# A change to a kernel

A Trainium2 kernel in Tile for eight cores. Each change is traced through the code before it is run; then its result is given, and at the end why.

## The inputs

From the reference program:

~~~python
D_MODEL = 1024
BATCH = 1
SEQ = 1024
DEPTH = 1
HEAD_DIM = 64
ROPE_THETA = 10000.0
NORM_EPS = 1e-6
NEG_INF = -1e30
BIG = 1e4
NSA_HEADS = 8
NSA_KV_HEADS = 2
NSA_GROUP = NSA_HEADS // NSA_KV_HEADS
CMP_BLOCK = 32
CMP_STRIDE = 16
CMP_HIDDEN = 256
SLC_BLOCK = 64
SLC_TOPN = 8
SLC_LOCAL = 2
WINDOW = 512
NSA_QCHUNK = 64
DSA_HEADS = 8
IDX_HEADS = 4
IDX_DIM = 64
DSA_TOPK_MAX = 256
DSA_QCHUNK = 128
D_FF = -(-8 * D_MODEL // (3 * 256)) * 256
IN_SPLIT = (
    NSA_HEADS * HEAD_DIM,
    NSA_KV_HEADS * HEAD_DIM,
    NSA_KV_HEADS * HEAD_DIM,
    NSA_KV_HEADS * HEAD_DIM,
    NSA_KV_HEADS * HEAD_DIM,
    NSA_KV_HEADS * HEAD_DIM,
    NSA_KV_HEADS * HEAD_DIM,
    3 * NSA_HEADS,
    DSA_HEADS * HEAD_DIM,
    HEAD_DIM,
    HEAD_DIM,
    IDX_HEADS * IDX_DIM,
    IDX_DIM,
    IDX_HEADS,
    2 * D_MODEL,
)
D_IN = sum(IN_SPLIT)
kernel_name = 'hybrid_nsa_dsa_gated_block'
_drawn_inputs = setup_float32
def setup_float32(seed: int = 0) -> dict:
    key = jax.random.key(0)
    ks = jax.random.split(key, 17)
    f32 = jnp.float32
    def w(k, shape, fan_in):
        return jax.random.normal(k, shape, f32) * fan_in ** -0.5
    def gain(k, shape):
        return 1.0 + 0.05 * jax.random.normal(k, shape, f32)
    return {
        'x': jax.random.normal(ks[0], (BATCH, SEQ, D_MODEL), f32),
        'norm_mix': gain(ks[1], (DEPTH, D_MODEL)),
        'w_in': w(ks[2], (DEPTH, D_MODEL, D_IN), D_MODEL),
        'cmp_pos_k': 0.1 * jax.random.normal(ks[3], (DEPTH, CMP_BLOCK, HEAD_DIM), f32),
        'cmp_w1_k': w(ks[4], (DEPTH, CMP_BLOCK * HEAD_DIM, CMP_HIDDEN), CMP_BLOCK * HEAD_DIM),
        'cmp_w2_k': w(ks[5], (DEPTH, CMP_HIDDEN, HEAD_DIM), CMP_HIDDEN),
        'cmp_pos_v': 0.1 * jax.random.normal(ks[6], (DEPTH, CMP_BLOCK, HEAD_DIM), f32),
        'cmp_w1_v': w(ks[7], (DEPTH, CMP_BLOCK * HEAD_DIM, CMP_HIDDEN), CMP_BLOCK * HEAD_DIM),
        'cmp_w2_v': w(ks[8], (DEPTH, CMP_HIDDEN, HEAD_DIM), CMP_HIDDEN),
        'w_branch_nsa': w(ks[9], (DEPTH, NSA_HEADS * HEAD_DIM, D_MODEL), NSA_HEADS * HEAD_DIM),
        'w_branch_dsa': w(ks[10], (DEPTH, DSA_HEADS * HEAD_DIM, D_MODEL), DSA_HEADS * HEAD_DIM),
        'w_out': w(ks[11], (DEPTH, D_MODEL, D_MODEL), D_MODEL),
        'norm_ffn': gain(ks[12], (DEPTH, D_MODEL)),
        'w_gate': w(ks[13], (DEPTH, D_MODEL, D_FF), D_MODEL),
        'w_up': w(ks[14], (DEPTH, D_MODEL, D_FF), D_MODEL),
        'w_down': w(ks[15], (DEPTH, D_FF, D_MODEL), D_FF),
        'norm_final': gain(ks[16], (D_MODEL,)),
    }
def setup_float32(seed=0):
    import zlib
    import numpy as np
    out = dict(_drawn_inputs(seed))
    spreads = {}
    factors = {'norm_mix': 3.323, 'cmp_pos_k': 8.0, 'cmp_pos_v': 3.856, 'norm_ffn': 3.703}
    for name, (base, spread) in spreads.items():
        noise = np.random.default_rng([zlib.crc32(name.encode()), seed]).standard_normal(out[name].shape)
        drawn = base * np.exp(spread * noise) if base else spread * noise
        out[name] = __import__('jax').numpy.asarray(drawn.astype(out[name].dtype))
    for name, factor in factors.items():
        out[name] = (out[name] * factor).astype(out[name].dtype)
    return out
def setup_inputs():
    return {k: jnp.asarray(v).astype(jnp.bfloat16) for k, v in setup_float32(0).items()}
~~~

## The kernel

This version passes the check below. Parts that the changes do not touch are left out, as marked.

~~~python
import ml_dtypes
import numpy as np
from concourse import bass, mybir
from concourse.libnrt import PhysicalAddress, get_dma_mask_from_physical
from concourse.replica_groups import logical_to_physical_core_id
F32 = mybir.dt.float32
F16 = mybir.dt.float16
BF = mybir.dt.bfloat16
U16 = mybir.dt.uint16
I32 = mybir.dt.int32
AF = mybir.ActivationFunctionType
OP = mybir.AluOpType
AX = mybir.AxisListType
NEG = -30000.0
S = 1024
TOPK = 256
def input_shard_spec():
    return {}
def _tables():
    half = 32
    inv = (10000.0 ** (-np.arange(half, dtype=np.float32) / half)).astype(np.float32)
    ang = np.arange(S, dtype=np.float32)[:, None] * inv[None, :]
# ... lines 23 to 36 left out
    hmr = np.tile((np.arange(4)[None, :] == (np.arange(128) // 32)[:, None]).astype(np.float32), (8, 1))
    io8 = np.tile(np.arange(1, 9, dtype=np.float32)[None, :], (1024, 1))
# ... lines 39 to 66 left out
def kernel(tc, ins, outs):
# ... lines 68 to 79 left out
    P_ = tc.tile_pool(name="persist", bufs=1)
    W_ = tc.tile_pool(name="wts", bufs=9)
    PS_ = tc.tile_pool(name="ps", bufs=1, space=bass.MemoryType.PSUM)
    AT = tc.tile_pool(name="att", bufs=1, side="right")
    with P_ as sb, W_ as wp, PS_ as ps:
        at = AT.__enter__()
        EP = tc.tile_pool(name="early", bufs=1)
# ... lines 87 to 90 left out
        def wload(view, shape, wp=wp):
            t = wp.tile([128, 4096], BF, name="w", tag="w")
            n = shape[0] * shape[1]
            v = t[:, 0:n].rearrange("p (k c) -> p k c", k=shape[0])
            hk = shape[0] // 2
            for a, b in ((0, hk), (hk, shape[0])):
                d = sp.dma_start(out=v[:, a:b, :], in_=view[:, a:b, :])
                if len(wq) >= 2:
                    tc.add_manual_dep(d.ins, wq[-2].ins.name, dep, reason="pace")
                wq.append(d)
            return v
        def big(name="big"):
            return ps.tile([128, 1024], F32, name=name, tag="big", bufs=2)
        def bank(name="st"):
            return ps.tile([128, 512], F32, name=name, tag="st", bufs=3)
        def trb(shape, dt=F16, name="tr"):
            return ps.tile(shape, dt, name=name, tag="st", bufs=3)
        def bc(ap, axis, shape):
            return ap.unsqueeze(axis).to_broadcast(shape)
        xk = tp.tile([128, 1024], BF, name="xk", tag="a1")
        xq = sb.tile([128, 1024], BF, name="xq")
        sp.dma_start(out=xk[:], in_=x[bass.ds(pid * 128, 128), :])
        gmix = tp.tile([128, 1024], BF, name="gmix", tag="a2")
# ... lines 114 to 116 left out
        c16 = sb.tile([128, 896], F16, name="c16")
        sp.dma_start(out=c16[:], in_=d_c16[:, :])
        csk = tp.tile([128, 96], F32, name="csk")
        sp.dma_start(out=csk[:], in_=d_cs[bass.ds(pid * 128, 128), :])
        small = sb.tile([128, 205], F32, name="small")
        cneg = at.tile([128, 1024], F16, name="cneg")
        r2 = at.tile([128, 8, 640], F16, name="r2")
        qall = at.tile([128, 6, 512], F16, name="qall")
        qtail = at.tile([128, 2, 256], F16, name="qtail")
# ... lines 126 to 135 left out
        eps = sb.tile([128, 1], F32, name="eps")
        pool.memset(eps[:], 1e-6)
        warm0 = sb.tile([128, 1], F32, name="warm0")
        act.activation(out=warm0[:], in_=eps[:], func=AF.Sqrt)
        def wcols(a, b):
            return w_in.rearrange("(k p) c -> p k c", p=128)[:, :, a:b]
# ... lines 142 to 153 left out
        for c in range(2):
            sp.dma_start(out=qtail[64:128, c, :], in_=d_qst[:, 512:768])
        wG = [wload(wcols(2268 + 512 * c, 2268 + 512 * (c + 1)), (8, 512)) for c in range(4)]
        wbr = [wload(ins[n][0].rearrange("(k p) c -> p k c", p=128), (4, 1024)) for n in ("w_branch_nsa", "w_branch_dsa")]
        wo_v = ins["w_out"][0].rearrange("(k p) c -> p k c", p=128)
        wo = [wload(wo_v[:, 4 * a:4 * a + 4, :], (4, 1024)) for a in range(2)]
        w2 = tp.tile([128, 2, 2, 64], BF, name="w2")
        post = tp.tile([128, 2, 16], BF, name="post")
# ... lines 162 to 165 left out
        def rsqrt_(ss, tag, newton):
            y = tp.tile([128, 4], F32, name="rs_y", tag=tag + "y")
            act.activation(out=y[:, 0:1], in_=ss, func=AF.Sqrt, scale=1.0 / 1024, bias=eps[:, 0:1])
            dve.reciprocal(out=y[:, 1:2], in_=y[:, 0:1])
            if not newton:
                return y[:, 1:2]
            v = tp.tile([128, 1], F32, name="rs_v", tag=tag + "v")
            dve.tensor_scalar(out=v[:], in0=ss, scalar1=1.0 / 1024, scalar2=1e-6, op0=OP.mult, op1=OP.add)
            dve.scalar_tensor_tensor(out=y[:, 2:3], in0=y[:, 1:2], scalar=v[:, 0:1], in1=y[:, 1:2], op0=OP.mult, op1=OP.mult)
            dve.tensor_scalar(out=y[:, 2:3], in0=y[:, 2:3], scalar1=-0.5, scalar2=1.5, op0=OP.mult, op1=OP.add)
            dve.tensor_tensor(out=y[:, 3:4], in0=y[:, 2:3], in1=y[:, 1:2], op=OP.mult)
            return y[:, 3:4]
        def mm(out, terms, first=True, last=True):
            n = len(terms)
            for i, (l, r_) in enumerate(terms):
                pe.matmul(out, lhsT=l, rhs=r_, start=(first and i == 0), stop=(last and i == n - 1), skip_group_check=True)
        def rope(dst, z, cs, nh, eng=None, after=None):
            dve = eng or nc.vector
            t2 = tp.tile([128, 8, 64], F32, name="ropet", tag="xT1k" if eng else "ropet", bufs=1)
# ... lines 185 to 188 left out
            if after is not None:
                tc.add_manual_dep(i0.ins, after.ins.name, nosync, reason="order")
            dve.tensor_tensor(out=dst[:, :, 32:64], in0=z[:, :, 32:64], in1=c, op=OP.mult)
            dve.tensor_tensor(out=t2[:, 0:nh, 0:32], in0=z[:, :, 32:64], in1=m, op=OP.mult)
            dve.tensor_tensor(out=t2[:, 0:nh, 32:64], in0=z[:, :, 0:32], in1=s_, op=OP.mult)
            dve.tensor_tensor(out=dst, in0=dst, in1=t2[:, 0:nh, :], op=OP.add)
        MS = tc.manual_schedule(engines={mybir.EngineType.PE, mybir.EngineType.Activation, mybir.EngineType.DVE})
        MS.__enter__()
        sums, gained, his, los = {}, {}, {}, {}
        T = {}
        def n_sum(tag, xsrc):
            junk = tp.tile([128, 1024], BF, name="junk", tag="junk")
            sums[tag] = tp.tile([128, 1], F32, name="ss", tag=tag + "ss")
            act.activation(out=junk[:], in_=xsrc, func=AF.Square, accum_out=sums[tag][:])
        def n_gain(tag, xsrc):
            gained[tag] = tp.tile([128, 1024], F32, name="xg", tag="rl", bufs=2)
            dve.tensor_tensor(out=gained[tag][:], in0=xsrc, in1=gmix[:], op=OP.mult)
        def n_hi(tag, r):
            his[tag] = tp.tile([128, 1024], F16, name="hi", tag="xhi" + tag)
            act.activation(out=his[tag][:], in_=gained[tag][:], func=AF.Copy, scale=r)
        def n_lo(tag, r):
            los[tag] = tp.tile([128, 1024], F16, name="lo", tag="xlo" + tag)
            dve.scalar_tensor_tensor(out=los[tag][:], in0=gained[tag][:], scalar=r, in1=his[tag][:], op0=OP.mult, op1=OP.subtract)
        def n_T(src, a, tag, copy):
            pt = ps.tile([128, 8, 128], F16, name="xT", tag="st", bufs=3)
            for k in range(8):
                pe.transpose(out=pt[:, k, :], in_=src[:, 128 * k:128 * k + 128], identity=ident)
            d = (at if (a, tag) == (0, "q") else tp).tile([128, 8, 128], F16, name="xT%d%s" % (a, tag), tag="xT%d%s" % (a, tag))
            copy(out=d[:], in_=pt[:])
            return d
        rk = tp.tile([128, 8, 64], F32, name="rk", tag="a3")
        sendi = tp.tile([128, 128], F16, name="sendi")
        send1 = tp.tile([128, 384], F16, name="send1")
        send2 = tp.tile([64, 5, 128], F16, name="send2")
        send3 = tp.tile([128, 5, 65], F16, name="send3")
        pool.memset(send3[:, :, 64:65], 1.0)
        ri = at.tile([128, 8, 128], F16, name="ri")
        r1 = tp.tile([128, 8, 384], F16, name="r1")
        r3 = at.tile([128, 8, 325], F16, name="r3")
        CC = tc.collective(replica_groups=[list(range(8))], shared_outs=[ri[:], r1[:], r2[0:64, :, :], r3[:]], sems=4)
# ... lines 229 to 240 left out
        kl = n_T(los["k"], 1, "k", dve.tensor_copy)
        zx = bank("zx")
        mm(zx[:, 0:64], [(kh[:, k, :], wI[:, k, 384:448]) for k in range(8)] + [(kl[:, k, :], wI[:, k, 384:448]) for k in range(8)])
        n_lo("q", rQ)
        qh = n_T(his["q"], 0, "q", act.copy)
        rope(rk[:, 0:1, :], zx[:, 0:64].rearrange("p (h d) -> p h d", d=64), csk[:], 1)
        ikp = tp.tile([128, 2, 64], F16, name="ikp")
# ... lines 248 to 253 left out
        cc.remote_dma_broadcast_einops(ri[:], sendi[:], remote_sem=s0, repeat="R p f -> S p R f")
        zi = bank("zi")
        mm(zi[:, 0:256], [(qh[:, k, :], wI[:, k, 128:384]) for k in range(8)] + [(ql[:, k, :], wI[:, k, 128:384]) for k in range(8)])
        zg = trb([128, 32], F32, name="zg")
        mm(zg[:, 0:4], [(qh[:, k, :], wI[:, k, 448:452]) for k in range(8)] + [(ql[:, k, :], wI[:, k, 448:452]) for k in range(8)])
        zk = bank("zk")
        mm(zk[:, 0:256], [(kh[:, k, :], wK0[:, k, 0:256]) for k in range(8)], last=False)
        mm(zk[:, 0:128], [(kl[:, k, :], wK0[:, k, 0:128]) for k in range(8)], first=False)
        riq = tp.tile([128, 8, 64], F32, name="riq", tag="rq", bufs=2)
        rope(riq[:, 0:4, :], zi[:, 0:256].rearrange("p (h d) -> p h d", d=64), csq, 4)
        iq3 = tp.tile([128, 2, 4, 64], F16, name="iq3")
        dve.tensor_copy(out=iq3[:, 0, :, :], in_=riq[:, 0:4, :])
        dve.tensor_tensor(out=iq3[:, 1, :, :], in0=riq[:, 0:4, :], in1=iq3[:, 0, :, :], op=OP.subtract)
        iw = tp.tile([128, 4], F32, name="iw")
        dve.tensor_copy(out=iw[:], in_=zg[:, 0:4])
        iqT = tp.tile([128, 4, 128], F16, name="iqT")
        iqL = tp.tile([128, 4, 128], F16, name="iqL")
        for part, dst in ((0, iqT), (1, iqL)):
            pq = bank("pq")
            for h in range(4):
                for a in range(2):
# ... lines 275 to 277 left out
        kcp = tp.tile([128, 6, 64], F16, name="kcp")
        act.copy(out=kcp[:, 4:6, :], in_=z0[:, 2:4, :])
        zk2 = big("zk2")
        mm(zk2[:, 512:640], [(kh[:, k, :], wI[:, k, 0:128]) for k in range(8)])
        mm(zk2[:, 0:256], [(kh[:, k, :], wK0[:, k, 256:512]) for k in range(8)])
        rope(rk[:, 1:3, :], z0[:, 0:2, :], csk[:], 2)
        dve.tensor_copy(out=kcp[:, 0:2, :], in_=rk[:, 1:3, :])
        dve.tensor_tensor(out=kcp[:, 2:4, :], in0=rk[:, 1:3, :], in1=kcp[:, 0:2, :], op=OP.subtract)
        mm(zk2[:, 256:512], [(kh[:, k, :], wK1[:, k, 0:256]) for k in range(8)])
        ptc = trb([128, 6, 64], F32, name="ptc")
        for c in range(6):
# ... lines 289 to 293 left out
        kz = tp.tile([128, 5, 64], F32, name="kz", tag="kz")
# ... lines 295 to 298 left out
        k16 = tp.tile([128, 5, 64], F16, name="k16")
# ... lines 300 to 302 left out
        score = at.tile([128, 1024], F32, name="score")
        def index_mm(h):
            pi = big("pi")
            for c in range(2):
                mm(pi[:, 512 * c:512 * c + 512], [(iqT[:, h, :], ikT[:, 4 * c:4 * c + 4, :]), (iqL[:, h, :], ikT[:, 4 * c:4 * c + 4, :])])
            rl = tp.tile([128, 1024], F32, name="rl", tag="rl", bufs=2)
            act.activation(out=rl[:], in_=pi[:], func=AF.Relu)
            if h == 0:
                dve.tensor_scalar(out=score[:], in0=rl[:], scalar1=iw[:, 0:1], scalar2=None, op0=OP.mult)
            else:
                dve.scalar_tensor_tensor(out=score[:], in0=rl[:], scalar=iw[:, h:h + 1], in1=score[:], op0=OP.mult, op1=OP.add)
# ... lines 314 to 331 left out
        V = r3[:].rearrange("p r (c d) -> p r c d", c=5)
        ROUNDS = 12
        ra = at.tile([128, 1], F32, name="ra")
        sn = at.tile([128, 1024], F32, name="sn")
        s16 = at.tile([128, 1024], F16, name="s16")
        nb0 = at.tile([128, 1], F32, name="nb0")
        pool.memset(nb0[:], 0.0)
        pre0 = at.tile([128, 1], F32, name="pre0")
        pool.memset(pre0[:], -0.5)
        cnt0 = at.tile([128, 1], F32, name="cnt0")
        rs_ = {"u": nb0, "pre": pre0, "k": 0}
        def normalise_scores():
            dve.tensor_reduce(out=ra[:], in_=score[:], axis=AX.X, op=OP.max, apply_absolute_value=True)
            dve.tensor_scalar(out=ra[:], in0=ra[:], scalar1=1e-30, scalar2=None, op0=OP.max)
            dve.reciprocal(out=ra[:], in_=ra[:])
            dve.scalar_tensor_tensor(out=sn[:], in0=score[:], scalar=ra[:, 0:1], in1=cneg, op0=OP.mult, op1=OP.add)
        def rnd():
            k = rs_["k"]
            assert k < ROUNDS
            rs_["k"] = k + 1
            sj = at.tile([128, 1024], F16, name="sj", tag="sj")
            cnt = at.tile([128, 1], F32, name="cnt", tag="cnt", bufs=2) if k else cnt0
            act.activation(out=sj[:], in_=(s16 if k else sn)[:], func=AF.Sign, scale=2.0 ** max(k - 1, 0), bias=rs_["u"][:, 0:1], accum_out=cnt[:])
            u = at.tile([128, 1], F32, name="u", tag="u", bufs=2)
            pool.tensor_scalar(out=u[:], in0=cnt[:], scalar1=float(2 * TOPK - S), scalar2=rs_["pre"][:, 0:1], op0=OP.is_lt, op1=OP.add)
            pre = at.tile([128, 1], F32, name="pre", tag="pre", bufs=2)
            pool.tensor_scalar(out=pre[:], in0=u[:], scalar1=2.0, scalar2=-0.5, op0=OP.mult, op1=OP.add)
            rs_["u"], rs_["pre"] = u, pre
        zq_ = tp.tile([128, 1024], F16, name="zeq", tag="a1")
        zr = tp.tile([128, 1024], F16, name="zrank", tag="a2")
        n0 = at.tile([128, 1], F32, name="n0")
        def zeros_0():
            dve.tensor_scalar(out=zq_[:], in0=sn[:], scalar1=0.0, scalar2=None, op0=OP.is_equal)
        def zeros_a():
            dve.tensor_tensor_scan(out=zr[:], data0=zq_[:], data1=zq_[:], initial=1024.0, op0=OP.add, op1=OP.max)
        def zeros_w():
            dve.tensor_scalar(out=n0[:], in0=zr[:, 1023:1024], scalar1=cnt0[:, 0:1], scalar2=2.0, op0=OP.subtract, op1=OP.mult)
            dve.tensor_scalar(out=n0[:], in0=n0[:], scalar1=1024.0, scalar2=None, op0=OP.add)
            dve.scalar_tensor_tensor(out=zq_[:], in0=zr[:], scalar=-4.0, in1=zq_[:], op0=OP.mult, op1=OP.mult)
        def zeros_b():
            dve.scalar_tensor_tensor(out=sn[:], in0=zq_[:], scalar=n0[:, 0:1], in1=sn[:], op0=OP.add, op1=OP.min)
        KO = [0, 256, 768, 1536, 2560]
        KD = at.tile([128, 2560], F16, name="KD")
        pool.memset(KD[64:96, :], 0.0)
        pool.memset(KD[64:65, :], 1.0)
        for j in range(4):
            sp.dma_start(out=KD[0:64, KO[j]:KO[j + 1]].rearrange("p (r t) -> p r t", t=128), in_=kT[0:64, 4, 0:2 * (j + 1), :])
        def topk():
            hi_ = at.tile([128, 1], F32, name="hi_")
            dve.tensor_scalar(out=hi_[:], in0=rs_["u"][:], scalar1=-2.0 ** (1 - ROUNDS), scalar2=2.0 ** -ROUNDS, op0=OP.mult, op1=OP.add)
            zk_ = at.tile([128, 1024], F16, name="zk_")
            need = at.tile([128, 1], F32, name="need")
            dve.tensor_scalar(out=zk_[:], in0=s16[:], scalar1=hi_[:, 0:1], scalar2=0.0, op0=OP.is_gt, op1=OP.add, accum_out=need[:])
            dve.scalar_tensor_tensor(out=score[:], in0=zk_[:], scalar=-8.0, in1=sn[:], op0=OP.mult, op1=OP.add)
            t8 = at.tile([128, 8], F32, name="t8")
            dve.max(out=t8[:], in_=score[:])
            dve.tensor_scalar(out=need[:], in0=need[:], scalar1=-1.0, scalar2=float(TOPK), op0=OP.mult, op1=OP.add)
            dve.tensor_scalar(out=need[:], in0=need[:], scalar1=8.0, scalar2=None, op0=OP.min)
            o8 = at.tile([128, 8], F32, name="o8")
            th = at.tile([128, 1], F32, name="th")
            dve.scalar_tensor_tensor(out=o8[:], in0=iota8, scalar=need[:, 0:1], in1=t8[:], op0=OP.is_equal, op1=OP.mult, accum_out=th[:])
            dve.tensor_scalar(out=th[:], in0=th[:], scalar1=-2.0, scalar2=None, op0=OP.max)
            for j in range(4):
                a, b = 32 * j, 32 * j + 32
                dve.tensor_scalar(out=KD[96:128, KO[j]:KO[j + 1]], in0=sn[a:b, 0:256 * (j + 1)], scalar1=th[a:b, 0:1], scalar2=None, op0=OP.is_lt)
        zqs, q16s, rqs = {}, {}, {}
        qFh = tp.tile([64, 8, 128], F16, name="qFh")
        qFl = tp.tile([64, 8, 128], F16, name="qFl")
        qlo = tp.tile([128, 8, 64], F16, name="qlo")
        def q_mm(name, terms):
            zqs[name] = bank("zq" + name)
            mm(zqs[name][:], terms)
        def q_rope(name):
            rqs[name] = tp.tile([128, 8, 64], F32, name="rq", tag="rq", bufs=2)
            rope(rqs[name][:], zqs[name][:].rearrange("p (h d) -> p h d", d=64), csq, 8)
            q16s[name] = tp.tile([128, 8, 64], F16, name="q16", tag="q16", bufs=2)
            dve.tensor_copy(out=q16s[name][:], in_=rqs[name][:])
        def q_rope_pool(name):
            zs = tp.tile([128, 8, 64], F32, name="zs", tag="xT0k")
            act.copy(out=zs[:].rearrange("p h d -> p (h d)"), in_=zqs[name][:])
            rqs[name] = tp.tile([128, 8, 64], F32, name="rq", tag="rq", bufs=2)
            rope(rqs[name][:], zs[:], csq, 8, eng=pool)
            q16s[name] = tp.tile([128, 8, 64], F16, name="q16", tag="q16", bufs=2)
            pool.tensor_copy(out=q16s[name][:], in_=rqs[name][:])
        def q_turn(src):
            pt = trb([64, 8, 128], name="pt")
            for h in range(8):
                pe.transpose(out=pt[:, h, :], in_=src[:, h, :], identity=ident)
            return pt
        def q_out(pt, c, g):
            act.copy(out=qall[0:64, c + g, :].rearrange("p (j h i) -> p h j i", j=4, h=4),
                     in_=pt[:, 4 * g:4 * g + 4, :].rearrange("p h (j i) -> p h j i", j=4))
        th_a = tp.tile([128, 24], F32, name="th_a")
        ga = tp.tile([128, 24], F16, name="ga")
        ga32 = tp.tile([128, 24], F32, name="ga32")
        gtmp = tp.tile([128, 24, 4], F32, name="gtmp")
        gsel = at.tile([128, 4, 3, 2], F32, name="gsel")
        zgs = []
        def gate_0():
            zgs.append(trb([128, 24], F32, name="zga"))
            mm(zgs[0][:], [(qh[:, k, :], wK1[:, k, 256:280]) for k in range(8)])
        def gate_a():
            act.activation(out=th_a[:], in_=ga32[:], func=AF.Tanh, scale=0.5)
            dve.tensor_scalar(out=ga[:], in0=th_a[:], scalar1=0.5, scalar2=0.5, op0=OP.mult, op1=OP.add)
        def gate_b():
            pg = trb([128, 4, 24], F32, name="pg")
            for j in range(4):
                pe.matmul(pg[:, j, :], lhsT=E4[:, 128 * j:128 * j + 128], rhs=ga[:], start=True, stop=True, skip_group_check=True)
            dve.tensor_tensor(out=gtmp[:], in0=pg[:].rearrange("p j (a h) -> p (j a) h", h=4), in1=bc(hm, 1, [128, 24, 4]), op=OP.mult)
            dve.tensor_reduce(out=gsel[:].rearrange("p j b g -> p (j b g)"), in_=gtmp[:], axis=AX.X, op=OP.add)
        sg = sb.tile([128, 2048], F16, name="sg")
        pgms = {}
        def gm(c):
            pgms[c] = bank("pgm")
            mm(pgms[c][:], [(qh[:, k, :], wG[c][:, k, :]) for k in range(8)])
        def gm_out(c):
            act.activation(out=sg[:, 512 * c:512 * c + 512], in_=pgms[c][:], func=AF.Tanh, scale=0.5)
        phs, pbs, bias = {}, {}, {}
        gel = tp.tile([128, 4, 128], F32, name="gel", tag="a3")
        g16 = tp.tile([128, 4, 128], F16, name="g16")
        glo = tp.tile([128, 2, 128], F16, name="glo")
        def c_bias(a):
            pb = ps.tile([128, 4], F32, name="pb", tag="o", bufs=1)
            for hc in range(2):
                mm(pb[:, hc:hc + 1], [(w1[a][:, l, 128 * hc:128 * hc + 128], post[:, a, l:l + 1]) for l in range(16)])
            bias[a] = tp.tile([128, 2], F32, name="bias%d" % a)
            pbs[a] = pb
        def c_bias_out(a):
            dve.tensor_copy(out=bias[a][:], in_=pbs[a][:, 0:2])
        def c_mm(a, hc):
            if hc == 0:
                phs[a] = bank("ph")
            terms = [(l, c0) for l in range(16) for c0 in ((0, 2) if a == 0 else (4,))]
            for i, (l, c0) in enumerate(terms):
                o = phs[a][:, 256 * hc:256 * hc + 256].rearrange("p (g n) -> p g n", g=2)[:, :, (1 if l < 8 else 0):(65 if l < 8 else 64)]
                mv = r1[:].rearrange("p r (c m e) -> p c r m e", c=6, e=8)[:, c0:c0 + 2, :, :, l % 8]
                pe.matmul(o.rearrange("p g (r m) -> p g r m", r=8), lhsT=w1[a][:, l, 128 * hc:128 * hc + 128], rhs=mv,
                          start=(i == 0), stop=(i == len(terms) - 1), skip_group_check=True)
        def c_gelu(a):
            for hc in range(2):
                act.activation(out=gel[:, 2 * a + hc, 0:126].rearrange("p (g n) -> p g n", g=2),
                               in_=phs[a][:, 256 * hc:256 * hc + 256].rearrange("p (g n) -> p g n", g=2)[:, :, 1:64],
                               func=AF.Gelu_apprx_tanh, bias=bias[a][:, hc:hc + 1])
        def c_round(a):
            dve.tensor_copy(out=g16[:, 2 * a:2 * a + 2, 0:126], in_=gel[:, 2 * a:2 * a + 2, 0:126])
            if a == 0:
                dve.tensor_tensor(out=glo[:, :, 0:126], in0=gel[:, 0:2, 0:126], in1=g16[:, 0:2, 0:126], op=OP.subtract)
        kch = tp.tile([64, 2, 64], F16, name="kch")
        kcl = tp.tile([64, 2, 64], F16, name="kcl")
        pool.memset(kch[:], 0.0)
        pool.memset(kcl[:], 0.0)
        vcs = tp.tile([64, 2, 64], F16, name="vcs")
        def c_keys():
            pkc = trb([64, 512], F32, name="pkc")
            mm(pkc[:, 0:126], [(w2[:, 0, hc, :], s_[:, hc, 0:126]) for hc in range(2) for s_ in (g16, glo)])
            pk_ = pkc[:, 0:126].rearrange("p (g n) -> p g n", g=2)
            dve.tensor_copy(out=kch[:, :, 0:63], in_=pk_)
            dve.tensor_tensor(out=kcl[:, :, 0:63], in0=pk_, in1=kch[:, :, 0:63], op=OP.subtract)
        def c_values():
            pvc = trb([64, 128], F32, name="pvc")
            for g in range(2):
                mm(pvc[0:63, 64 * g:64 + 64 * g], [(g16[:, 2 + hc, 63 * g:63 * g + 63], w2[:, 1, hc, :]) for hc in range(2)])
            act.copy(out=vcs[0:63, :, :], in_=pvc[0:63, :].rearrange("p (g d) -> p g d", g=2))
        sc = tp.tile([128, 8, 64], F32, name="sc", tag="xT0k")
        mxc = tp.tile([128, 8], F32, name="mxc")
        ec = tp.tile([128, 8, 64], F32, name="ec", tag="xT1k")
        zc = tp.tile([128, 8], F32, name="zc")
        pc16 = tp.tile([128, 8, 64], F16, name="pc16")
        pcs = tp.tile([128, 2, 64], F32, name="pcs")
        bs = tp.tile([128, 2, 16], F32, name="bs")
        selb = tp.tile([128, 2, 16], F32, name="selb")
        m8 = tp.tile([128, 2, 8], F32, name="m8")
        sadd = tp.tile([128, 2, 64], F16, name="sadd")
        pool.memset(sadd[:], 0.0)
        acc = at.tile([128, 2, 4, 64], F32, name="acc")
        pT = tp.tile([64, 2, 512], F16, name="pT", tag="xhik")
        pos = []
        def cmp_scores():
            psc = bank("psc")
            for h in range(8):
                g = h // 4
                mm(psc[:, 64 * h:64 * h + 64], [(qFh[:, h, :], kch[:, g, :]), (qFl[:, h, :], kch[:, g, :]), (qFh[:, h, :], kcl[:, g, :])])
            dve.tensor_tensor(out=sc[:], in0=psc[:].rearrange("p (h n) -> p h n", h=8), in1=bc(cmask, 1, [128, 8, 64]), op=OP.add)
            dve.tensor_reduce(out=mxc[:], in_=sc[:], axis=AX.X, op=OP.max)
            dve.tensor_tensor(out=sc[:], in0=sc[:], in1=bc(mxc[:], 2, [128, 8, 64]), op=OP.subtract)
        def cmp_exp():
            act.activation(out=ec[:], in_=sc[:], func=AF.Exp, scale=0.125)
        def cmp_probs():
            dve.tensor_reduce(out=zc[:], in_=ec[:], axis=AX.X, op=OP.add)
            dve.reciprocal(out=zc[:], in_=zc[:])
            dve.tensor_scalar(out=zc[:], in0=zc[:], scalar1=anyv, scalar2=None, op0=OP.mult)
            dve.tensor_tensor(out=ec[:], in0=ec[:], in1=bc(zc[:], 2, [128, 8, 64]), op=OP.mult)
            for g in range(2):
                dve.tensor_reduce(out=pcs[:, g, :], in_=ec[:, 4 * g:4 * g + 4, :].rearrange("p h n -> p n h"), axis=AX.X, op=OP.add)
            dve.tensor_reduce(out=bs[:], in_=pcs[:].rearrange("p g (j f) -> p g j f", f=4), axis=AX.X, op=OP.add)
            dve.tensor_tensor(out=bs[:, :, 1:16], in0=bs[:, :, 1:16], in1=pcs[:, :, 3:60:4], op=OP.add)
            dve.tensor_tensor(out=bs[:], in0=bs[:], in1=bc(keep, 1, [128, 2, 16]), op=OP.mult)
            dve.tensor_tensor(out=bs[:], in0=bs[:], in1=bc(addc, 1, [128, 2, 16]), op=OP.add)
            for g in range(2):
                dve.max(out=m8[:, g, :], in_=bs[:, g, :])
                dve.match_replace(out=selb[:, g, :], in_to_replace=m8[:, g, :], in_values=bs[:, g, :], imm_value=-3e38)
            dve.tensor_scalar(out=sadd[:, :, 1:17], in0=selb[:], scalar1=-2e38, scalar2=NEG, op0=OP.is_ge, op1=OP.mult)
        def slc_rows():
            for g in range(2):
                pse = bank("pse")
                pe.matmul(pse[64:128, :], lhsT=sadd[:, g, :], rhs=E4, start=True, stop=True, skip_group_check=True)
                act.copy(out=qall[64:96, 2 + g, :], in_=pse[64:96, :])
        def cmp_round():
            pool.tensor_copy(out=pc16[:], in_=ec[:])
        def cmp_turn():
            ppt = trb([64, 8, 128], name="ppt")
            for h in range(8):
                pe.transpose(out=ppt[:, h, :], in_=pc16[:, h, :], identity=ident)
            for g in range(2):
                act.copy(out=pT[:, g, :].rearrange("p (j h i) -> p h j i", j=4, h=4),
                         in_=ppt[:, 4 * g:4 * g + 4, :].rearrange("p h (j i) -> p h j i", j=4))
        def cmp_out():
            po = bank("po")
            for g in range(2):
                for j in range(4):
                    pe.matmul(po[:, 64 * (4 * g + j):64 * (4 * g + j) + 64], lhsT=pT[0:63, g, 128 * j:128 * j + 128], rhs=vcs[0:63, g, :], start=True, stop=True, skip_group_check=True)
            for g in range(2):
                t = at.tile([128, 4, 64], F32, name="ct", tag="ft", bufs=2)
                dve.tensor_tensor(out=t[:], in0=po[:, 256 * g:256 * g + 256].rearrange("p (j d) -> p j d", j=4),
                                  in1=bc(gsel[:, :, 0, g], 2, [128, 4, 64]), op=OP.mult)
                pool.tensor_tensor(out=acc[:, g, :, :], in0=acc[:, g, :, :], in1=t[:], op=OP.add)
        zst = [at.tile([128, 4, 65], F16, name="zst%d" % a) for a in range(6)]
# ... lines 559 to 561 left out
        def keys(kind, kc, j, k0, k1, K):
            if kind == "dsa":
                return KD[0:K, KO[j] + k0:KO[j] + k1]
            return kT[0:K, kc, k0 // 128:k1 // 128, :]
        def pieces(kind, qi, j, k0, k1):
# ... lines 567 to 579 left out
            return res
        def s_phase(B):
            kind, qi, kc, _ = B
            st = zst[nblk[0]]
            nblk[0] += 1
            for j in range(4):
                lo_k = max(0, 256 * (j - 2)) if kind == "win" else 0
                n = 256 * (j + 1) - lo_k
                t, off = (bank if j < 2 else big)("s%d" % j), 0
                for a in range(0, n, 512):
                    for k0, k1, q, K in pieces(kind, qi, j, lo_k + a, lo_k + min(n, a + 512)):
                        pe.matmul(t[:, off + k0 - lo_k:off + k1 - lo_k], lhsT=q, rhs=keys(kind, kc, j, k0, k1, K),
                                  start=True, stop=True, skip_group_check=True)
                dve.tensor_reduce(out=st[:, j, 64:65], in_=t[:, off:off + n], axis=AX.X, op=OP.max, negate=True)
            return st
        def r_phase(B, st):
            kind, qi, kc, _ = B
            pr = trb([65, 512], F32, name="pr")
            for j in range(4):
                pe.matmul(pr[:, 128 * j:128 * j + 128], lhsT=st[:, j, :], rhs=ident, start=True, stop=True, skip_group_check=True)
            act.copy(out=qall[64:65, qi, :], in_=pr[64:65, :])
            if kind == "win":
                act.copy(out=qtail[64:65, qi, :], in_=pr[64:65, 256:512])
        def t_phase(B):
            kind, qi, kc, fin = B
            o_ = ps.tile([128, 4, 65], F32, name="o", tag="o", bufs=1)
            def pv(p, j1, pt):
                for e in range(2):
                    for j in range(p, j1):
                        pe.matmul(o_[:, j, :], lhsT=pt[:, e, 128 * (j - p):128 * (j - p) + 128], rhs=V[:, 2 * p + e, kc, :],
                                  start=(p == 0 and e == 0 and j == 0), stop=(p == 3 and e == 1), skip_group_check=True)
            late = None
            for p in range(4):
                j1 = min(4, p + 3) if kind == "win" else 4
                w = 128 * (j1 - p)
                s_ = (big if p < 2 else bank)("sT")[:].rearrange("p (e c) -> p e c", e=2)
                for e in range(2):
                    kt = 2 * p + e
                    run = []
                    for j in range(p, j1):
                        for k0, k1, q, K in pieces(kind, qi, j, 128 * kt, 128 * kt + 128):
                            run.append((j, q, K))
                    i = 0
                    while i < len(run):
                        j, q, K = run[i]
                        m = i + 1
                        if K == 96:
                            while m < len(run) and run[m][2] == 96:
                                m += 1
                            q = qall[0:96, qi, 128 * j:128 * (j + m - i)]
                        pe.matmul(s_[:, e, 128 * (j - p):128 * (j - p + m - i)], lhsT=keys(kind, kc, j, 128 * kt, 128 * kt + 128, K),
                                  rhs=q, start=True, stop=True, skip_group_check=True)
                        i = m
                pt = at.tile([128, 2, 512], F16, name="pt", tag="pt", bufs=3)
                act.activation(out=pt[:, :, 0:w], in_=s_[:, :, 0:w], func=AF.Exp, scale=0.125)
                if late:
                    pv(*late)
                late = (p, j1, pt)
                yield
            pv(*late)
            rz = at.tile([128, 4], F32, name="rz", tag="rz", bufs=2)
            dve.reciprocal(out=rz[:], in_=o_[:, :, 64])
            fin(o_, rz)
        def fin_nsa(branch, g, last):
            def f(o_, rz):
                dve.tensor_tensor(out=rz[:], in0=rz[:], in1=gsel[:, :, branch, g], op=OP.mult)
                if not last:
                    dve.tensor_tensor(out=acc[:, g, :, :], in0=o_[:, :, 0:64], in1=bc(rz[:], 2, [128, 4, 64]), op=OP.mult)
                    return
                t = at.tile([128, 4, 64], F32, name="ft", tag="ft", bufs=2)
                dve.tensor_tensor(out=t[:], in0=o_[:, :, 0:64], in1=bc(rz[:], 2, [128, 4, 64]), op=OP.mult)
                pool.tensor_tensor(out=oa[:, g, :, :], in0=acc[:, g, :, :], in1=t[:], op=OP.add)
            return f
        def fin_dsa(g):
            def f(o_, rz):
                dve.tensor_tensor(out=ob[:, g, :, :], in0=o_[:, :, 0:64], in1=bc(rz[:], 2, [128, 4, 64]), op=OP.mult)
            return f
        def to_T(o, d, g):
            po_ = bank("poT")
            for j in range(4):
                for a in range(2):
                    pe.matmul(po_[64 * a:64 * a + 64, 0:256].rearrange("p (c t) -> p c t", c=2)[:, :, 32 * j:32 * j + 32],
                              lhsT=o[:, g, j, :], rhs=pick[:, a, :], start=True, stop=True, skip_group_check=True)
            act.copy(out=d[:, 2 * g:2 * g + 2, :].rearrange("p c t -> p (c t)"), in_=po_[:, 0:256])
        def branch(oT, w, dst, gate):
            py = big("py")
            for c in range(2):
                mm(py[:, 512 * c:512 * c + 512], [(oT[:, k, :], w[:, k, 512 * c:512 * c + 512]) for k in range(4)])
            dve.scalar_tensor_tensor(out=dst, in0=gate, scalar=1.0, in1=py[:], op0=OP.add, op1=OP.mult)
        BW = [("win", g, 2 + g, fin_nsa(2, g, False)) for g in range(2)]
        BS = [("slc", 2 + g, g, fin_nsa(1, g, True)) for g in range(2)]
        BD = [("dsa", 4 + g, 4, fin_dsa(g)) for g in range(2)]
        q_mm("b", [(qh[:, k, :], wQb[:, k, :]) for k in range(8)])
        q_rope_pool("b")
        normalise_scores()
        rnd()
        act.copy(out=s16[:], in_=sn[:])
        q_mm("a", [(qh[:, k, :], wQa[:, k, :]) for k in range(8)] + [(ql[:, k, :], wQa[:, k, :]) for k in range(8)])
        gate_0()
        c_bias(0)
        rnd()
        q_rope("a")
        dve.tensor_copy(out=ga32[:], in_=zgs[0][:])
        c_bias_out(0)
        dve.tensor_tensor(out=qlo[:], in0=rqs["a"][:], in1=q16s["a"][:], op=OP.subtract)
        zeros_0()
        zeros_a()
        c_mm(0, 0)
        c_mm(0, 1)
        rnd()
        pt = q_turn(q16s["a"])
        dve.tensor_copy(out=qFh[:], in_=pt[:])
        for g in range(2):
            dve.tensor_copy(out=qall[0:64, g, :].rearrange("p (j h i) -> p h j i", j=4, h=4),
                            in_=qFh[:, 4 * g:4 * g + 4, :].rearrange("p h (j i) -> p h j i", j=4))
        dve.tensor_copy(out=qtail[0:64, :, :], in_=qall[0:64, 0:2, 256:512])
        pt = q_turn(qlo)
        dve.tensor_copy(out=qFl[:], in_=pt[:])
        rnd()
        c_bias(1)
        c_bias_out(1)
        c_gelu(0)
        gate_a()
        c_round(0)
        zeros_w()
        c_mm(1, 0)
        c_mm(1, 1)
        c_keys()
        rnd()
        rnd()
        c_gelu(1)
        cmp_scores()
        zeros_b()
        rnd()
        dve.tensor_copy(out=qall[0:64, 2:4, :], in_=qall[0:64, 0:2, :])
        c_round(1)
        rnd()
        st0 = s_phase(BW[0])
        gate_b()
        cmp_exp()
        rnd()
        rnd()
        rnd()
        rnd()
        cmp_probs()
        r_phase(BW[0], st0)
        t0 = t_phase(BW[0])
        next(t0)
        next(t0)
        st1 = s_phase(BW[1])
        next(t0)
        next(t0)
        slc_rows()
        cmp_round()
        next(t0, None)
        r_phase(BW[1], st1)
        t1 = t_phase(BW[1])
        next(t1)
        next(t1)
        c_values()
        st2 = s_phase(BS[0])
        next(t1)
        next(t1)
        cmp_turn()
        gm(0)
        gm_out(0)
        next(t1, None)
        r_phase(BS[0], st2)
        t2 = t_phase(BS[0])
        next(t2)
        next(t2)
        st3 = s_phase(BS[1])
        pt = q_turn(q16s["b"])
        q_out(pt, 4, 0)
        q_out(pt, 4, 1)
        next(t2)
        cmp_out()
        EP.__exit__(None, None, None)
        W2_ = tc.tile_pool(name="wts2", bufs=6, reuse_waits="tile")
        w2p = W2_.__enter__()
        LP = tc.tile_pool(name="late", bufs=1, reuse_waits="tile")
        tp = LP.__enter__()
        oa = tp.tile([128, 2, 4, 64], F16, name="oa")
        ob = tp.tile([128, 2, 4, 64], F16, name="ob")
        m1 = tp.tile([128, 1024], F16, name="m1")
        wg_v = ins["w_gate"][0].rearrange("(k p) c -> p k c", p=128)
        wu_v = ins["w_up"][0].rearrange("(k p) c -> p k c", p=128)
        wd_v = ins["w_down"][0].rearrange("(k p) c -> p k c", p=128)
        gffn = tp.tile([128, 1024], BF, name="gffn")
        pool.dma_start(out=gffn[:], in_=ins["norm_ffn"][0:1, :].to_broadcast([128, 1024]))
        gfin = tp.tile([128, 1024], BF, name="gfin")
        pool.dma_start(out=gfin[:], in_=ins["norm_final"][:].unsqueeze(0).to_broadcast([128, 1024]))
        ffw = []
        for c in range(6):
            n = 512 if c < 5 else 256
            ffw += [(v[:, :, 512 * c:512 * c + n], (8, n)) for v in (wg_v, wu_v)]
        for a in range(6):
            nk = 4 if a < 5 else 2
            ffw.append((wd_v[:, 4 * a:4 * a + nk, :], (nk, 1024)))
        ffw = [wload(v, sh, wp=w2p if 3 <= i < 9 else wp) for i, (v, sh) in enumerate(ffw)]
        oaT = tp.tile([128, 4, 128], F16, name="oaT")
        obT = tp.tile([128, 4, 128], F16, name="obT")
        next(t2)
        r_phase(BS[1], st3)
        next(t2, None)
        topk()
        t3 = t_phase(BS[1])
        next(t3)
        next(t3)
        gm(1)
        gm_out(1)
        st4 = s_phase(BD[0])
        next(t3)
        next(t3)
        to_T(oa, oaT, 0)
        next(t3, None)
        r_phase(BD[0], st4)
        t4 = t_phase(BD[0])
        next(t4)
        next(t4)
        st5 = s_phase(BD[1])
        next(t4)
        to_T(oa, oaT, 1)
        next(t4)
        gm(2)
        gm_out(2)
        next(t4, None)
        r_phase(BD[1], st5)
        gm(3)
        gm_out(3)
        t5 = t_phase(BD[1])
        next(t5)
        branch(oaT, wbr[0], m1[:], sg[:, 0:1024])
        next(t5)
        to_T(ob, obT, 0)
        next(t5)
        next(t5)
        next(t5, None)
        m2 = tp.tile([128, 1024], F16, name="m2")
        mgT = tp.tile([128, 8, 128], F16, name="mgT")
        to_T(ob, obT, 1)
        pys = [bank("py%d" % c) for c in range(2)]
        for k in (0, 2):
            for c in range(2):
                mm(pys[c][:], [(obT[:, k + e, :], wbr[1][:, k + e, 512 * c:512 * c + 512]) for e in range(2)], first=k == 0, last=k == 2)
        for c in range(2):
            cs_ = slice(512 * c, 512 * c + 512)
            dve.scalar_tensor_tensor(out=m2[:, cs_], in0=sg[:, 1024 + 512 * c:1536 + 512 * c], scalar=1.0, in1=pys[c][:], op0=OP.add, op1=OP.mult)
            dve.tensor_tensor(out=m2[:, cs_], in0=m2[:, cs_], in1=m1[:, cs_], op=OP.add)
        AT.__exit__(None, None, None)
        L2 = tc.tile_pool(name="late2", bufs=1, side="right", reuse_waits="tile")
        l2 = L2.__enter__()
        hres = l2.tile([128, 1024], F32, name="hres")
        hg = tp.tile([128, 1024], BF, name="hg")
        hT = tp.tile([128, 8, 128], BF, name="hT")
        identb = sb.tile([128, 128], BF, name="identb")
        pool.tensor_copy(out=identb[:], in_=ident)
        junk2 = l2.tile([128, 1024], BF, name="junk2")
        ss2 = l2.tile([128, 2], F32, name="ss2")
        ssh = l2.tile([128, 1], F32, name="ssh")
        def turned(src, dst, c, idn, dt):
            pt = trb([128, 4, 128], dt=dt, name="ptT")
            for k in range(4):
                pe.transpose(out=pt[:, k, :], in_=src[:, 512 * c + 128 * k:512 * c + 128 * k + 128], identity=idn)
            (dve.tensor_copy if c else act.copy)(out=dst[:, 4 * c:4 * c + 4, :], in_=pt[:])
        for c in range(2):
            turned(m2, mgT, c, ident, F16)
        ph2 = [bank("pho%d" % c) for c in range(2)]
        for a, c in ((0, 0), (0, 1), (1, 0), (1, 1)):
            mm(ph2[c][:], [(mgT[:, k, :], wo[a][:, k % 4, 512 * c:512 * c + 512]) for k in range(4 * a, 4 * a + 4)], first=a == 0, last=a == 1)
        for c in range(2):
            cs_ = slice(512 * c, 512 * c + 512)
            dve.scalar_tensor_tensor(out=hres[:, cs_], in0=ph2[c][:], scalar=0.5, in1=xq[:, cs_], op0=OP.mult, op1=OP.add)
            dve.tensor_tensor(out=hg[:, cs_], in0=hres[:, cs_], in1=gffn[:, cs_], op=OP.mult)
            turned(hg, hT, c, identb[:], BF)
            act.activation(out=junk2[:, cs_], in_=hres[:, cs_], func=AF.Square, accum_out=ss2[:, c:c + 1])
        dve.tensor_tensor(out=ssh[:], in0=ss2[:, 0:1], in1=ss2[:, 1:2], op=OP.add)
        MS.__exit__(None, None, None)
        rh = rsqrt_(ssh[:], "ffn", False)
        tp = l2
        OC = ((0, 256), (256, 640), (640, 1024))
        every = [tp.tile([128, 8, hi - lo], BF, name="every%d" % c) for c, (lo, hi) in enumerate(OC)]
        snd = tp.tile([128, 1024], BF, name="snd")
        snds = [snd[:, lo:hi] for lo, hi in OC]
        OCC = tc.collective(replica_groups=[list(range(8))], shared_outs=[e[:] for e in every], sems=len(OC))
        oc = OCC.__enter__()
        ffa = tp.tile([128, 2816], F16, name="ffa")
        aT = tp.tile([128, 22, 128], F16, name="aT")
        for c in range(6):
            n = 512 if c < 5 else 256
            wg, wu = ffw[2 * c], ffw[2 * c + 1]
            pf = big("pf")
            mm(pf[:, 0:n], [(hT[:, k, :], wg[:, k, :]) for k in range(8)])
            mm(pf[:, 512:512 + n], [(hT[:, k, :], wu[:, k, :]) for k in range(8)])
            sl = tp.tile([128, 512], F32, name="sl", tag="sl", bufs=2)
            act.activation(out=sl[:, 0:n], in_=pf[:, 0:n], func=AF.Silu, scale=rh)
            dve.scalar_tensor_tensor(out=ffa[:, 512 * c:512 * c + n], in0=pf[:, 512:512 + n], scalar=rh, in1=sl[:, 0:n], op0=OP.mult, op1=OP.mult)
            pt = trb([128, 4, 128], name="paT")
            for k in range(n // 128):
                pe.transpose(out=pt[:, k, :], in_=ffa[:, 512 * c + 128 * k:512 * c + 128 * k + 128], identity=ident)
            dve.tensor_copy(out=aT[:, 4 * c:4 * c + n // 128, :], in_=pt[:, 0:n // 128, :])
        warm = tp.tile([128, 1], F32, name="warm")
        act.activation(out=warm[:], in_=sl[:, 0:1], func=AF.Square)
        act.activation(out=warm[:], in_=warm[:], func=AF.Sqrt)
        ss3 = tp.tile([128, 3], F32, name="ss3")
        for c, (lo, hi) in enumerate(((0, 512), (512, 800), (800, 1024))):
            cs_ = slice(lo, hi)
            pd = bank("pd%d" % c)[:, 0:hi - lo]
            mm(pd, [(aT[:, k, :], ffw[12 + k // 4][:, k % 4, cs_]) for k in range(22)])
            dve.tensor_tensor(out=hres[:, cs_], in0=pd, in1=hres[:, cs_], op=OP.add)
            act.activation(out=junk2[:, cs_], in_=hres[:, cs_], func=AF.Square, accum_out=ss3[:, c:c + 1])
        ssf = tp.tile([128, 1], F32, name="ssf")
# ... lines 892 to 917 left out
    def __enter__(self):
        return self
    def __exit__(self, *a):
        return False
~~~

## The check

Each version is built for the chip and then run in the instruction-level simulator with its race detector on. The run must end, and the outputs must be finite and agree with the reference within bounds. A version can fail by a data race, a semaphore race, a deadlock, NaN or inf, wrong values, a read of memory that it has not written, or a refusal by the build. The simulator fills memory that was never written with NaN and refuses most reads of bytes that still belong to an earlier tile. Tile gives a tile its slot at its first write; tiles of one tag take their slots in the order in which the code first writes them, while other ready work may be reordered; a deadlock over slots is found when the kernel is built. The race detector takes semaphore waits and drains, with what follows from them, as order. Queue order serves between TensorE's matmuls and transposes, except in the row-tile case below; on another engine it does not order a compute instruction's write after an earlier compute instruction's read, whatever the distance. It also counts as data races, when nothing orders them, two engines on one PSUM bank and 32-partition quadrant, reads included; two matmuls from different row tiles of one tiling mode into one bank and quadrant; and two Pool instructions in which different Q7 cores both read or both write the same 16 partitions, the cores being counted from each operand's start partition. A wait on an engine's compute instruction covers its earlier compute instructions. Most reads of SBUF or PSUM bytes last written under another tensor's name are refused, padding included.

## Change 1, to the kernel above

~~~diff
--- before.py
+++ after.py
@@ -385,6 +385,7 @@
             dve.scalar_tensor_tensor(out=score[:], in0=zk_[:], scalar=-8.0, in1=sn[:], op0=OP.mult, op1=OP.add)
             t8 = at.tile([128, 8], F32, name="t8")
             dve.max(out=t8[:], in_=score[:])
+            yield
             dve.tensor_scalar(out=need[:], in0=need[:], scalar1=-1.0, scalar2=float(TOPK), op0=OP.mult, op1=OP.add)
             dve.tensor_scalar(out=need[:], in0=need[:], scalar1=8.0, scalar2=None, op0=OP.min)
             o8 = at.tile([128, 8], F32, name="o8")
@@ -441,9 +442,10 @@
             dve.tensor_reduce(out=gsel[:].rearrange("p j b g -> p (j b g)"), in_=gtmp[:], axis=AX.X, op=OP.add)
         sg = sb.tile([128, 2048], F16, name="sg")
         pgms = {}
-        def gm(c):
-            pgms[c] = bank("pgm")
-            mm(pgms[c][:], [(qh[:, k, :], wG[c][:, k, :]) for k in range(8)])
+        def gm(c, half):
+            if half == 0:
+                pgms[c] = bank("pgm")
+            mm(pgms[c][:], [(qh[:, k, :], wG[c][:, k, :]) for k in range(4 * half, 4 * half + 4)], first=half == 0, last=half == 1)
         def gm_out(c):
             act.activation(out=sg[:, 512 * c:512 * c + 512], in_=pgms[c][:], func=AF.Tanh, scale=0.5)
         phs, pbs, bias = {}, {}, {}
@@ -720,39 +722,41 @@
         rnd()
         rnd()
         rnd()
+        st1 = s_phase(BW[1])
+        r_phase(BW[0], st0)
         rnd()
         cmp_probs()
-        r_phase(BW[0], st0)
         t0 = t_phase(BW[0])
         next(t0)
         next(t0)
-        st1 = s_phase(BW[1])
+        r_phase(BW[1], st1)
         next(t0)
         next(t0)
-        slc_rows()
-        cmp_round()
-        next(t0, None)
-        r_phase(BW[1], st1)
         t1 = t_phase(BW[1])
         next(t1)
+        next(t0, None)
+        slc_rows()
         next(t1)
+        cmp_round()
+        cmp_turn()
         c_values()
         st2 = s_phase(BS[0])
+        gm(0, 0)
         next(t1)
+        gm(0, 1)
+        gm_out(0)
         next(t1)
-        cmp_turn()
-        gm(0)
-        gm_out(0)
+        pt = q_turn(q16s["b"])
+        q_out(pt, 4, 0)
+        q_out(pt, 4, 1)
         next(t1, None)
+        st3 = s_phase(BS[1])
         r_phase(BS[0], st2)
+        tk = topk()
         t2 = t_phase(BS[0])
         next(t2)
         next(t2)
-        st3 = s_phase(BS[1])
-        pt = q_turn(q16s["b"])
-        q_out(pt, 4, 0)
-        q_out(pt, 4, 1)
-        next(t2)
+        next(tk)
         cmp_out()
         EP.__exit__(None, None, None)
         W2_ = tc.tile_pool(name="wts2", bufs=6, reuse_waits="tile")
@@ -779,20 +783,26 @@
         ffw = [wload(v, sh, wp=w2p if 3 <= i < 9 else wp) for i, (v, sh) in enumerate(ffw)]
         oaT = tp.tile([128, 4, 128], F16, name="oaT")
         obT = tp.tile([128, 4, 128], F16, name="obT")
+        r_phase(BS[1], st3)
+        gm(1, 0)
         next(t2)
-        r_phase(BS[1], st3)
-        next(t2, None)
-        topk()
+        gm(1, 1)
+        gm_out(1)
+        next(t2)
         t3 = t_phase(BS[1])
         next(t3)
+        next(t2, None)
+        next(tk, None)
         next(t3)
-        gm(1)
-        gm_out(1)
+        gm(2, 0)
+        gm(2, 1)
+        gm_out(2)
+        next(t3)
         st4 = s_phase(BD[0])
-        next(t3)
         next(t3)
         to_T(oa, oaT, 0)
         next(t3, None)
+        gm(3, 0)
         r_phase(BD[0], st4)
         t4 = t_phase(BD[0])
         next(t4)
@@ -801,18 +811,16 @@
         next(t4)
         to_T(oa, oaT, 1)
         next(t4)
-        gm(2)
-        gm_out(2)
         next(t4, None)
+        gm(3, 1)
+        gm_out(3)
         r_phase(BD[1], st5)
-        gm(3)
-        gm_out(3)
         t5 = t_phase(BD[1])
+        next(t5)
         next(t5)
         branch(oaT, wbr[0], m1[:], sg[:, 0:1024])
         next(t5)
         to_T(ob, obT, 0)
-        next(t5)
         next(t5)
         next(t5, None)
         m2 = tp.tile([128, 1024], F16, name="m2")
~~~

### Trace

**1. The hunks.**
- `topk` gains a bare `yield` after `dve.max(out=t8[:], ...)`. It becomes a generator over the `at` tiles `hi_`, `zk_`, `need`, `t8`, `o8`, `th`, `score`, `KD`.
- `gm(c, half)`: the eight-term sum into one "st" bank is cut into k 0..3 and k 4..7.
- Schedule, first part: `s_phase(BW[1])` and `r_phase(BW[0])` go before the last `rnd()`. `r_phase(BW[1])`, `slc_rows`, `cmp_round`, `cmp_turn`, `q_turn`/`q_out` and `s_phase(BS[1])` move up, and `t1` starts before `t0` ends.
- Schedule, after the early pool closes: `t3` starts before `t2` ends, topk's second half comes after `t2`, and the `gm` halves are spread out.
- Schedule, end: `gm(3, 0)` precedes `r_phase(BD[0])`, `gm(3, 1)` follows the end of `t4`, and `branch` runs one `t5` step later.

**2. Does topk run in full, and early enough?** `tk = topk()` executes nothing. `next(tk)` runs through `dve.max`. `next(tk, None)` runs from `need` to the four writes of `KD[96:128, KO[j]:KO[j + 1]]`. The first reader of those rows is `st4 = s_phase(BD[0])`, which is written after `next(tk, None)`. The first half needs the last `u`. Calls of `rnd`: one after `normalise_scores`, then numbers 2, 3, 4, then two after `c_keys` (6), one after `zeros_b` (7), one after `c_round(1)` (8), three after `cmp_exp` (11) and the one before `cmp_probs` (12). That equals `ROUNDS = 12`, and all of them precede `next(tk)`. `sn` got its last write in `zeros_b`. No bare call `topk()` remains as a statement that would silently do nothing.

**3. Is each attention generator run to its end?** `t_phase` yields four times, so it needs five nexts.
- t0: two, two after `r_phase(BW[1])`, then `next(t0, None)`: five.
- t1: one before t0's end, one after `slc_rows`, one after `gm(0, 0)`, one after `gm_out(0)`, then the final one: five.
- t2: two, one between the halves of `gm(1)`, one after `gm_out(1)`, then the final one: five.
- t3: one, one after topk's end, one after `gm_out(2)`, one after `st4`, then the final one: five.
- t4 is unchanged at five. t5: two, one after `branch`, one after `to_T(ob, obT, 0)`, then the final one: five.

No `fin` is lost.

**4. Tag "o" has one slot. Do t0 and t1 both hold it?** On the first next `late` is None, so `pv` is not called and `o_` is not written; only `sT` and `pt` are. Tile gives the slot at the first write, which for t1 comes on its second next. `next(t0, None)` has by then written the readers `dve.reciprocal(out=rz[:], in_=o_[:, :, 64])` and `fin(o_, rz)`. t3 against t2 has the same shape: `next(t3)`, `next(t2, None)`, `next(tk, None)`, `next(t3)`. The overlap never demands two "o" slots.

**5. Tag "pt" has three slots.** After four nexts t0 holds only p=3's `pt`, since `pv` for p=2 was issued on the fourth. t1's first next adds one, which makes two live. On its second next t1 briefly holds two of its own, t0's being consumed. Three suffice.

**6. Does any -max row get written before its s_phase reads it?** `r_phase` writes `qall[64:65, qi, :]`, and for "win" `qtail[64:65, qi, :]`.
- BW: `st1` uses qi=1 and `r_phase(BW[0])` writes qi=0. `r_phase(BW[1])` comes after `st1` and before t1.
- BS: `slc_rows` rewrites rows 64..95 of qi 2 and 3. It precedes `st2` and `st3`, and both `r_phase` calls follow. A `slc_rows` after an `r_phase(BS)` would wipe the row; none is so placed.
- BD: `q_out(pt, 4, g)` writes rows 0..63 of qi 4 and 5, before `st4`.

`zst[nblk[0]]` still goes 0..5 in the order st0..st5. The operands built in `pieces` are partly left out; no verdict rests on them.

**7. The compressed branch.** `cmp_round` writes `pc16` on Pool and `cmp_turn` reads it just after; Tile supplies that semaphore. `cmp_out` reads `pT` and `vcs`, both written earlier. It adds into `acc[:, g]`, which `fin_nsa(2, g, False)` writes at the ends of t0 and t1, both before `cmp_out`. The final read in `fin_nsa(1, g, True)` occurs at the ends of t2 and t3, afterwards.

**8. Is the split sum right?** Half 0: `first=True, last=False`, so start falls on k=0 only. Half 1: `first=False`, so k=4..7 carry no start. The Trainium skill's PSUM page says a matmul without first_mm adds where the bit is set, and that first_mm clears bits over the whole bank on the quadrants written. A start by another group in pgm's bank would turn the second half into an overwrite. `pgms[c]` fills all 512 columns of its own bank, and its tile lives until `gm_out`, so no other tile can sit there. Both halves use 128-row operands, so the row tile is the same. Nothing reads between the halves.

**9. Can the held bank starve "st" (three slots)?** `gm(0, 0)` is held over t1's p=2 `sT`, one tile. `gm(1, 0)` likewise over t2's p=2. `gm(3, 0)` is the long one: after it come `pr`, `s0`, `s1`, t4's `sT` for p=2, `poT` and `sT` for p=3, six "st" tiles before `gm(3, 1)`. PE follows code order, so a strict rotation by three would make `s1` ask for pgm's slot and block the PE before `gm(3, 1)`. Tile, however, takes slots from a free pool rather than by rotation. With pgm in one slot, two remain. `pr` is released by `act.copy(out=qall[64:65, qi, :], ...)`, `s0` and `s1` by their `tensor_reduce`, each `sT` by its exp, and `poT` by its copy; every one is written before the next-but-one tile. Two slots carry all six, and no waiter depends on a later PE instruction. "big" never gains a held tile.

**10. Lifetimes across `EP.__exit__`.** After it, `gm` reads `qh`, which `n_T` puts in `at` for `(0, "q")`, and `wG` in `wp`. topk's second half uses `at` tiles and `iota8`, whose defining line is left out but which the passing code also read after the exit. The transposes of `q16s["b"]` precede the exit. topk's first-half tiles, about 2 KiB mostly in `zk_`, are now written while the early pool is open, but they lie in `at`, and the change adds no tile.

**11. Weight slots and outputs.** The wG reads still run c=0..3, so feed-forward loads wait on releases in the old order, and none of those loads is needed before `gm(3, 1)`. `branch` reads `sg[:, 0:1024]`, filled by `gm_out(0)` and `gm_out(1)`. `sg[:, 1024:2048]` is filled by `gm_out(2)` and `gm_out(3)`, before `m2`. `to_T(ob, obT, 0)` follows t4's `fin`.

**12. Weighing.** No order is broken, no generator is cut short, and each tag keeps enough slots. The riskiest access is pgm3's bank held open through t4; it closes on the free-pool allocation together with `first=half == 0`. What remains is the builder's slot handling. The forecast is that the check passes.

Verdict before the run: it passes the check (chance of passing: 80 in 100).

### Result

The version passed the check.

## Why change 1 passed

A near version deadlocked:

~~~text
concourse.bass_interp.DeadlockException: Deadlock detected!
Tile o_1086 (needed by I-1105, InstMatmult from kernel.py::611) is waiting for a slot of tag 'o' (without tag= or offset=, a tile's tag is its name) of pool 'ps' (bufs=1); all of that tag's slots are held by o_1032.
Tile w_1291 (needed by I-1292, InstDMACopy from kernel.py::97) is waiting for a slot of tag 'w' (without tag= or offset=, a tile's tag is its name) of pool 'wts' (bufs=9); all of that tag's slots are held by w_1288, w_173, w_176, w_179, w_182, w_185, w_188, w_191, w_194.
If the tiles on a line above must be live at the same time, raise bufs= for their tag or give some of them another tag.
[cut]
~~~

From that version to this one:

~~~diff
--- before.py
+++ after.py
@@ -735,7 +735,7 @@
         t1 = t_phase(BW[1])
         next(t1)
-        next(t1)
         next(t0, None)
         slc_rows()
+        next(t1)
         cmp_round()
         cmp_turn()
~~~

The riskiest place is the single PSUM slot of tag "o", because t1 now starts before t0 ends. The deciding rule is partly in the code, `tag="o", bufs=1`, and partly Tile's: a tile takes its slot at its first write. On a generator's first `next`, `late` is None, so only `sT` and `pt` are written. The second `next` calls `pv(*late)`, the first write of `o_`.

In this version `next(t0, None)` stands before that second `next(t1)`. It issues t0's last `pv`, then `dve.reciprocal(out=rz[:], in_=o_[:, :, 64])` and `fin(o_, rz)`, the last readers of t0's `o_`. The slot can then be freed.

The near version put both `next(t1)` calls first. Its message fits: `o_1086`, needed by the matmul I-1105, waits while `o_1032` holds the slot. These are t1's and t0's `o_`, since the one line that differs moves a `next(t1)` behind `next(t0, None)`. The engines under `manual_schedule` keep code order, so t0's final `pv` stood behind the blocked matmul and its readers never came.

The `w_1291` line is likely a consequence: eight earlier weight tiles and `w_1288` fill the nine slots, while some of their readers sit behind the same matmul. t3 against t2 has the safe order too.

On a chip. No chip run of this version is shown, and a pass in the simulator leaves that open.

The trace in hindsight. Step 4 decided it. It saw that `o_` is first written on the second `next`, and that `next(t0, None)` comes before that for t1, as `next(t2, None)` does for t3. That is exactly the order the near version lacked. Step 1 is wrong on one point, on which no verdict rested: `slc_rows` and `cmp_round` do not move up. They stood before `next(t0, None)` and now come after it. The recounts agree: twelve `rnd` calls, five `next` calls for each generator, and six "st" tiles between `gm(3, 0)` and `gm(3, 1)`.

Step 12 ranked the held `pgm` bank above tag "o". The pass settles that doubt, and step 9's reliance on slots from a free pool rather than rotation. Step 6 rested nothing on the left-out part of `pieces`, and step 10 took `iota8` from a left-out line.

To carry over. When generators that share a one-slot tag are interleaved, find the step at which each first writes its tile, and check that the earlier generator's last readers of the slot are written before it on engines kept in code order.
